# A change to a kernel

A Trainium2 kernel in Tile. Each change is traced through the code before it is run; then its result is given, and at the end why.

## The inputs

From the reference program:

~~~python
D_MODEL = 1024
BATCH = 1
SEQ = 256
DEPTH = 2
CHUNK = 64
QBLK = 128
A_HEADS = 4
A_DQK = 64
A_DV = 2 * A_DQK
B_HEADS = 4
B_DH = 128
C_HEADS = 4
C_DK = 128
C_DV = 256
ROPE_BASE = 10000.0
N_BRANCH = 3
D_FF = 2816
CONV_W = 3
LN_EPS = 1e-5
ALPHA = (2 * DEPTH) ** 0.25
BETA = (8 * DEPTH) ** -0.25
SPLITS = (A_HEADS * 2 * A_DQK, A_HEADS * 2 * A_DQK, A_HEADS * A_DV,
          B_HEADS * B_DH, B_HEADS * B_DH, B_HEADS * B_DH, B_HEADS,
          C_HEADS * C_DK, C_HEADS * C_DK, C_HEADS * C_DV, C_HEADS * C_DV,
          N_BRANCH * D_MODEL)
D_IN = int(sum(SPLITS))
SPLIT_IDX = tuple(int(v) for v in np.cumsum(SPLITS)[:-1])
N_MIXERS = 2
N_EVEN = (DEPTH + 1) // 2
N_ODD = DEPTH // 2
ALPHA_2 = (2.0 * DEPTH) ** 0.25
BETA_INIT = (8.0 * DEPTH) ** -0.25
GDN_K_HEADS = 4
GDN_V_HEADS = 8
GDN_HEAD_K = 128
GDN_HEAD_V = 128
GDN_KDIM = GDN_K_HEADS * GDN_HEAD_K
GDN_VDIM = GDN_V_HEADS * GDN_HEAD_V
GDN_CONV = 4
GDN_CHUNK = 64
GDN_QKV = 2 * GDN_KDIM + GDN_VDIM
def setup_inputs(seed=0):
    out = dict(first_inputs(seed))
    for name, value in second_inputs(seed + 1).items():
        if name != "x":
            out[name + "_2"] = value
    return out
def setup_inputs(seed=0):
    import zlib
    import numpy as np
    out = dict(_drawn_inputs(seed))
    spreads = {}
    factors = {'b_in': 4.112,
     'lam_q1': 43.81,
     'lam_k1': 5.207,
     'lam_q2': 8.0,
     'lam_k2': 5.32,
     'g_diff': 8.0,
     'g_ret': 8.0,
     'b_conv': 8.0,
     'a_norm_w_2': 18.332,
     'b_b_in_2': 5.057,
     'b_sinks_2': 8.0,
     'rel_bias_2': 3.052}
    for name, (base, spread) in spreads.items():
        noise = np.random.default_rng([zlib.crc32(name.encode()), seed]).standard_normal(out[name].shape)
        drawn = base * np.exp(spread * noise) if base else spread * noise
        out[name] = __import__('jax').numpy.asarray(drawn.astype(out[name].dtype))
    for name, factor in factors.items():
        out[name] = (out[name] * factor).astype(out[name].dtype)
    return out
~~~

## The kernel

This version passes the check below. Parts that the changes do not touch are left out, as marked.

~~~python
import math
from contextlib import ExitStack, contextmanager, nullcontext
import numpy as np
import concourse.bass as bass
from concourse import mybir
from concourse.masks import make_identity
F32 = mybir.dt.float32
F32R = mybir.dt.float32r
U32 = mybir.dt.uint32
I32 = mybir.dt.int32
AF = mybir.ActivationFunctionType
ALU = mybir.AluOpType
# ... lines 13 to 17 left out
class K:
    def __init__(self, ctx, tc, nraw=5, nhl=4, nunit=18):
# ... lines 20 to 23 left out
        self.raws, self.nraw = [], 0
# ... lines 25 to 30 left out
        self.raws.append((ctx.enter_context(tc.tile_pool(name="raw", bufs=nraw)), nraw))
# ... lines 32 to 40 left out
    def scope(self, ctx, nunit, nraw=0, nhl=0):
        tc = self.tc
        self.nunit = nunit
        self.raws, self.hls = self.raws[:1], self.hls[:1]
        if nraw:
            self.raws.append((ctx.enter_context(tc.tile_pool(name="raw2", bufs=nraw)), nraw))
        if nhl:
            self.hls.append((ctx.enter_context(tc.tile_pool(name="hl2", bufs=nhl)), nhl))
        self.act = ctx.enter_context(tc.tile_pool(name="act", bufs=1))
        self.sm = ctx.enter_context(tc.tile_pool(name="sm", bufs=2))
# ... lines 51 to 57 left out
    def behind(self, f):
        def g():
            with self.pinned(self.mark):
# ... lines 61 to 69 left out
    def unit(self, shape, name, dt=F32):
        n = int(np.prod(shape[1:]))
        t = self.act.tile([128, 1024], dt, tag="u", name=name, bufs=self.nunit)
        if len(shape) == 2:
            return t[:, :n]
        v = t[:, :n]
        if len(shape) == 3:
            return v.rearrange("p (a b) -> p a b", a=shape[1])
        return v.rearrange("p (a b c) -> p a b c", a=shape[1], b=shape[2])
# ... lines 79 to 83 left out
    def rawtile(self):
        t = self.rotate(self.raws, self.nraw)[0].tile([128, 2048], F32, tag="raw", name="raw")
        self.nraw += 1
        return t
    def load(self, src, k, n):
        t = self.rawtile()
        v = t[:, : k * n].rearrange("p (k n) -> p k n", k=k)
        self.last_load = self.nc.sync.dma_start(v, src)
        return v
    def split(self, raw, k, n):
# ... lines 94 to 100 left out
        if self.fresh > 2:
            for q in range(0, k, k // 2):
                qs = slice(q, q + k // 2)
                self.nc.scalar.activation(hv[:, qs], raw[:, qs], AF.Copy)
                with self.pinned(self.pow if self.fresh == 3 and q else None):
                    self.nc.gpsimd.tensor_tensor(lv[:, qs], raw[:, qs], hv[:, qs].bitcast(F32), op=ALU.subtract)
        else:
            with self.pinned(self.markA if self.fresh else None):
                self.nc.scalar.activation(hv, raw, AF.Copy)
            with self.pinned(self.mark if self.fresh else None):
# ... lines 111 to 133 left out
    def after(self, marks):
        with self.pinned(marks[0]), self.pinned(marks[1]):
# ... lines 136 to 138 left out
    def param(self, dst, src):
        if self.first_load is None:
            return self.nc.gpsimd.dma_start(dst, src)
        with self.pinned(self.first_load):
            return self.nc.sync.dma_start(dst, src)
    def pinned(self, ins):
        return self.tc.issue_after(ins.ins) if ins is not None else nullcontext()
# ... lines 146 to 148 left out
class Norm:
# ... lines 150 to 152 left out
    def half(self, c, t):
# ... lines 154 to 162 left out
        if t:
            with s.pinned(s.last_mm):
                self.transposes(0)
            self.affine(0)
            with s.pinned(last):
# ... lines 168 to 173 left out
        if t:
            with s.pinned(last):
# ... lines 176 to 263 left out
class Block1:
# ... lines 265 to 301 left out
    def brow(self, src):
        t = self.s.act.tile([128, 512], F32, tag="brow", name="brow", bufs=2)
        self.s.param(t, src.to_broadcast([128, 512]))
# ... lines 305 to 398 left out
    def lnrows(self, l, i):
        s, a = self.s, self.a
        g = s.unit([128, 1024], "lng")
        b = s.unit([128, 1024], "lnb")
        s.nc.gpsimd.dma_start(g, a["ln_g"][l, i:i + 1, :].to_broadcast([128, 1024]))
        s.nc.gpsimd.dma_start(b, a["ln_b"][l, i:i + 1, :].to_broadcast([128, 1024]))
# ... lines 405 to 413 left out
    def lam(self, l):
# ... lines 415 to 417 left out
        s.param(v, a["lam"][l:l + 1, :].to_broadcast([128, 256]))
        v = v.rearrange("p (m x d) -> p m x d", m=2, x=2)
        pr = s.sm.tile([128, 2, 64], F32, tag="lamp", name="lamp", bufs=1)
        with s.pinned(s.mark):
# ... lines 422 to 429 left out
    def mixer(self, l, xh, xl):
# ... lines 431 to 437 left out
        with s.pinned(s.mark):
            nc.vector.tensor_scalar(bTq, bT[:, 8:12], SQB, None, op0=ALU.mult)
        gd = A.tile([128, 512], F32, tag="gd", name="gd")
        s.param(gd, a["g_diff"][l:l + 1, :].to_broadcast([128, 512]))
        with s.pinned(s.mark):
# ... lines 443 to 642 left out
    def ev_rot(self, cT):
        s, nc = self.s, self.s.nc
        def ev(c, t, ps, b):
# ... lines 646 to 649 left out
            cb = self.cos[:, t, None, :].to_broadcast([128, 4, 64])
            sb = self.sin[:, t, None, :].to_broadcast([128, 4, 64])
# ... lines 652 to 730 left out
    def run(self, x, nxt):
# ... lines 732 to 762 left out
        s.first_load = s.last_load
# ... lines 764 to 827 left out
class Block2:
# ... lines 829 to 848 left out
    def lnrows(self, i, j):
# ... lines 850 to 853 left out
        else:
            g = s.unit([128, 1024], "lng")
            b = s.unit([128, 1024], "lnb")
        s.nc.gpsimd.dma_start(g, a["ln_g2"][i, j:j + 1, :].to_broadcast([128, 1024]))
        s.nc.gpsimd.dma_start(b, a["ln_b2"][i, j:j + 1, :].to_broadcast([128, 1024]))
        return g, b
    def resid(self, i, j, xh, xl, w, nk, x, transposed=True, mid=None, part=None):
# ... lines 861 to 884 left out
        with s.pinned(s.pow):
# ... lines 886 to 889 left out
        with s.pinned(s.markD):
            s.scale_rows(x[:, 1, :], g, b)
        return xT
    def gdn(self, xh, xl):
# ... lines 894 to 897 left out
        nc.gpsimd.dma_start(normw, a["gdn_norm"].to_broadcast([128, 128]))
# ... lines 899 to 901 left out
        def conv(i, dst):
            def ev(u):
# ... lines 904 to 920 left out
                for t in range(2):
                    nc.vector.tensor_tensor(vb[t][:, h0:h0 + 2, :], pt[:, t], bvs[:, t, h0:h0 + 2, None].to_broadcast([128, 2, 128]), op=ALU.mult)
# ... lines 923 to 939 left out
        def rep2(v):
            return v[:, :, :, None].to_broadcast([128, 2, 4, 2])
# ... lines 942 to 954 left out
        def rep4(v):
            return v[:, :, None, :].to_broadcast([128, 4, 2, 64])
# ... lines 957 to 965 left out
        for t in range(2):
            d = s.act.tile([128, 8, 64], F32, tag="tmp", name="dg", bufs=4)
            nc.vector.tensor_tensor(d, pf[t], gcum[:, t, :, None].to_broadcast([128, 8, 64]), op=ALU.subtract)
            nc.vector.scalar_tensor_tensor(A[:, t], d, -1.0, self.maskL[:, None, :].to_broadcast([128, 8, 64]), op0=ALU.mult, op1=ALU.add)
            nc.vector.tensor_tensor(QT[:, t], d, self.maskT[:, None, :].to_broadcast([128, 8, 64]), op=ALU.add)
# ... lines 971 to 975 left out
        for t in range(2):
            pk_ = inner(kT, t, "pkk")
            dg = s.act.tile([128, 4, 64], F32, tag="tmp", name="dgk", bufs=4)
            nc.vector.tensor_tensor(dg, pk_, self.eye[:, None, :].to_broadcast([128, 4, 64]), op=ALU.mult)
# ... lines 980 to 988 left out
        for t in range(2):
            ready = nc.vector.tensor_tensor(A[:, t], A[:, t], b2[:, t, :, None].to_broadcast([128, 8, 64]), op=ALU.mult)
        rk = rsqrt(ss)
        with s.pinned(ready):
# ... lines 993 to 997 left out
        for t in range(2):
# ... lines 999 to 1001 left out
            pb = pt[:, :, None, :].to_broadcast([128, 4, 2, 128])
            for dst, sc in ((nkb[t], nbe), (kd[t], egl)):
                sv = sc[:, t].rearrange("p (k r) -> p k r", r=2)[:, :, :, None].to_broadcast([128, 4, 2, 128])
                nc.vector.tensor_tensor(dst.rearrange("p (k r) d -> p k r d", r=2), sv, pb, op=ALU.mult)
        for i in (0, 1):
            with s.pinned(ready if i else None):
# ... lines 1008 to 1017 left out
        def ev_z(c, t, ps, _):
            v = zs[t][:, c * 512:(c + 1) * 512]
            nc.scalar.activation(v, ps, AF.Silu)
            nc.vector.scalar_tensor_tensor(v.rearrange("p (h d) -> p h d", h=4), v.rearrange("p (h d) -> p h d", h=4), 128.0 ** 0.5,
                                           normw[:, None, :].to_broadcast([128, 4, 128]), op0=ALU.mult, op1=ALU.mult)
        gemm_tok(s, xh, xl, lambda c: a["gdn_in_z"][c], 8, ev_z, [0])
        with s.pinned(s.last_mm):
# ... lines 1025 to 1047 left out
        def chunk(c):
# ... lines 1049 to 1052 left out
            if c < 3:
                sn = s.unit([128, 8, 128], "st")
                if c > 0:
                    nc.vector.tensor_tensor(sn, st, dl[:, c, :, None].to_broadcast([128, 8, 128]), op=ALU.mult)
# ... lines 1057 to 1073 left out
            if c > 0:
                for g in range(2):
# ... lines 1076 to 1079 left out
                    nc.vector.tensor_tensor(o[t][r, gr[g], :], p1[r], eg[r, t, gr[g], None].to_broadcast([64, 4, 128]), op=ALU.mult)
# ... lines 1081 to 1102 left out
        def norm(t):
            sq = sqs[t]
            for g in range(2):
                sv = sq[:, gr[g]]
                nc.vector.tensor_tensor(sv.rearrange("p (k r) -> p k r", r=2), sv.rearrange("p (k r) -> p k r", r=2),
                                        ep[:, t, 2 * g:2 * g + 2, None].to_broadcast([128, 2, 2]), op=ALU.add)
# ... lines 1109 to 1127 left out
    def gates(self, xh, xl):
# ... lines 1129 to 1137 left out
        nc.gpsimd.dma_start(par[:, 0, :], a["gdn_alog"].to_broadcast([128, 8]))
        nc.gpsimd.dma_start(par[:, 1, :], a["gdn_dt"].to_broadcast([128, 8]))
# ... lines 1140 to 1147 left out
        nc.vector.tensor_tensor(xx, z[:, :, 8:16], par[:, 1:2, :].to_broadcast([128, 2, 8]), op=ALU.add)
# ... lines 1149 to 1155 left out
        nc.vector.scalar_tensor_tensor(g, xx, -1.0, ea[:, None, :].to_broadcast([128, 2, 8]), op0=ALU.mult, op1=ALU.mult)
# ... lines 1157 to 1170 left out
        for t in range(2):
            rg = s.act.tile([128, 8, 64], F32, tag="tmp", name="rg", bufs=4)
            nc.vector.tensor_tensor(rg, self.tri64[:, None, :].to_broadcast([128, 8, 64]), g[:, t, :, None].to_broadcast([128, 8, 64]), op=ALU.mult)
# ... lines 1174 to 1177 left out
    def inverse_diag(self, A):
# ... lines 1179 to 1199 left out
        for j in range(31):
            n, w = 31 - j, j // 2 + 1
            tv = tmp[:, :n * w].rearrange("p (i k) -> p i k", i=n)
            g.tensor_tensor(tv, L[:, j + 1:, j:j + 1].to_broadcast([128, n, w]), X[:, j:j + 1, :w].to_broadcast([128, n, w]), op=ALU.mult)
# ... lines 1204 to 1253 left out
    def bias_table(self):
# ... lines 1255 to 1264 left out
        nc.gpsimd.dma_start(dr, tb[:, None, :].to_broadcast([16, 128, 384]))
# ... lines 1266 to 1272 left out
    def swa_params(self):
# ... lines 1274 to 1277 left out
        with s.pinned(s.mark):
            nc.vector.tensor_scalar(bq, bT[:, :8], 0.125, None, op0=ALU.mult)
        sink = s.xp.tile([128, 16], F32, name="sink")
        nc.gpsimd.dma_start(sink, a["sinks"].to_broadcast([128, 16]))
        nsink = s.xp.tile([128, 16], F32, name="nsink")
        with s.pinned(s.mark):
            nc.vector.tensor_scalar(nsink, sink, -1.0, None, op0=ALU.mult)
        self.swa_par = bT, bq, sink, nsink
    def swa(self, xh, xl, dr, fill):
# ... lines 1287 to 1310 left out
        with s.pinned(s.markA):
# ... lines 1312 to 1323 left out
        for i in range(10):
# ... lines 1325 to 1330 left out
            if i >= 2:
                with s.pinned(st[min(i, 7)]["last"]):
# ... lines 1333 to 1374 left out
    def values(self, c, v, yh, yl):
# ... lines 1376 to 1386 left out
        nc.vector.tensor_tensor(y.rearrange("p j m d -> p m j d"), po[:, :, :64].rearrange("p (m j) d -> p m j d", m=2),
                                sm.rearrange("p (m j) o -> p m j o", m=2).to_broadcast([128, 2, 2, 64]), op=ALU.mult)
# ... lines 1389 to 1419 left out
    same = (i[:, None] // 64) == (i[None] // 64)
# ... lines 1421 to 1442 left out
class Router:
# ... lines 1444 to 1469 left out
    def route(self):
# ... lines 1471 to 1481 left out
        idx = self.iota[:, None, :8].to_broadcast([128, 2, 8])
        nc.vector.tensor_tensor(s1, idx, mf[:, :, 0:1].to_broadcast([128, 2, 8]), op=ALU.is_equal)
        nc.vector.tensor_tensor(s2, idx, mf[:, :, 1:2].to_broadcast([128, 2, 8]), op=ALU.is_equal)
# ... lines 1485 to 1493 left out
        with s.pinned(last):
# ... lines 1495 to 1501 left out
            nc.vector.tensor_tensor(s1, s1, w[:, :, 2:3].to_broadcast([128, 2, 8]), op=ALU.mult)
            nc.vector.tensor_tensor(s2, s2, w[:, :, 3:4].to_broadcast([128, 2, 8]), op=ALU.mult)
            nc.vector.tensor_tensor(gate, s1, s2, op=ALU.add)
        s.mark = last
def moe(s, x, xT, a, out, router):
# ... lines 1507 to 1515 left out
    with s.pinned(router.copied):
# ... lines 1517 to 1523 left out
    def gather(es, base, then=None):
# ... lines 1525 to 1528 left out
                last = nc.vector.tensor_scalar(P[:, t, i, :], iota[:, 1:129], float(base), rk[:, t, er], op0=ALU.add, op1=ALU.is_equal)
        if then:
            with s.pinned(last):
                then()
        if base == 0 and CAP < 128:
            nc.vector.memset(P[:, :, :, CAP:].bitcast(F32), 0.0)
        xg = [[s.unit([128, 8, 128], "xg", F32R) for _ in range(2)] for _ in es]
        for q in range(2):
            for k0 in range(0, 8, 2):
                pt = s.ps.tile([128, 2, n, 128], F32, tag="ms", name="pg", bufs=3)
                for j in range(2):
                    for t in range(2):
                        nc.tensor.matmul(pt[:, j], xt[q][t][:, (k0 + j) * 128:(k0 + j + 1) * 128], P[:, t], start=(t == 0), stop=(t == 1))
                for i in range(n):
                    if q == 0:
                        nc.scalar.activation(xg[i][q][:, k0:k0 + 2, :], pt[:, :, i, :], AF.Copy)
                    else:
                        nc.vector.tensor_copy(xg[i][q][:, k0:k0 + 2, :], pt[:, :, i, :])
        PTs = []
        for i in range(n):
            pt = s.ps.tile([128, 2, 128], F32, tag="ms", name="ptT", bufs=3)
            for t in range(2):
                nc.tensor.transpose(pt[:, t, :], P[:, t, i, :].bitcast(F32), s.ident)
            PT = s.act.tile([128, 2, 128], F32R, tag="PT", name="PT", bufs=3)
            nc.scalar.activation(PT, pt, AF.Copy)
            PTs.append(PT)
        return [(xg[i], PTs[i]) for i in range(n)]
    def expert(e, er, xg, PT):
        xgh, xgl = xg
        dn = [s.ps.tile([128, 512], F32, tag="dn", name="dn", bufs=2) for h in range(2)]
        def down(c, hT):
            for h in range(2):
                r = s.load(w("moe_down", e, h)[:, c * 4:(c + 1) * 4, :], 4, 512)
                for k in range(4):
                    if k % 2 == 0:
                        wh, wl = s.split(r[:, k:k + 2], 2, 512)
                    s.mm3(dn[h], hT[:, 0, k, :], hT[:, 1, k, :], wh[:, k % 2, :], wl[:, k % 2, :], start=(c == 0 and k == 0), stop=(c == NCH - 1 and k == 3))
        pend = None
        for c in range(NCH):
            acts = []
            for nm in ("moe_gate", "moe_up"):
                pg = s.ps.tile([128, 512], F32, tag="mm", name="pg_" + nm, bufs=3)
                for p in range(2):
                    r = s.load(w(nm, e, c)[:, p * 4:(p + 1) * 4, :], 4, 512)
                    for k in range(4):
                        kk = p * 4 + k
                        if k % 2 == 0:
                            wh, wl = s.split(r[:, k:k + 2], 2, 512)
                        s.mm3(pg, xgh[:, kk, :], xgl[:, kk, :], wh[:, k % 2, :], wl[:, k % 2, :], start=(kk == 0), stop=(kk == 7))
                acts.append(pg)
            if pend is not None:
                down(*pend)
            hh = s.act.tile([128, 512], F32, tag="tmp", name="hh", bufs=4)
            nc.scalar.activation(hh, acts[0], AF.Silu)
            nc.vector.tensor_tensor(hh, hh, acts[1], op=ALU.mult)
            hT = s.unit([128, 2, 4, 128], "hT", F32R)
            pt = s.ps.tile([128, 4, 128], F32, tag="ms", name="pth", bufs=3)
            for j in range(4):
                nc.tensor.transpose(pt[:, j, :], hh[:, j * 128:(j + 1) * 128], s.ident)
            s.hilo(hT[:, 0], hT[:, 1], pt)
            pend = (c, hT)
        down(*pend)
        y = [s.unit([128, 2, 512], "ysb", F32R) for _ in range(2)]
        for h in range(2):
            s.hilo(y[0][:, h, :], y[1][:, h, :], dn[h])
        for h in range(2):
            for t in range(2):
                sp = s.ps.tile([128, 512], F32, tag="ms", name="sp", bufs=3)
                for q in range(2):
                    nc.tensor.matmul(sp, PT[:, t, :], y[q][:, h, :], start=(q == 0), stop=(q == 1))
                av = acc[t][:, h * 512:(h + 1) * 512]
                nc.vector.scalar_tensor_tensor(av, sp, gate[:, t, er], av, op0=ALU.mult, op1=ALU.add)
    NCH = 7
    def w(nm, e, c):
        if isinstance(e, int):
            return a[nm][e, c]
        return a[nm][bass.ds(e, 1), c].rearrange("o p k n -> (o p) k n")
    nxt = gather([slice(0, 1), slice(1, 2)], 0, low)
    for e in range(E):
        cur = nxt[e % 2]
        expert(e, slice(e, e + 1), *cur)
        if e % 2 and e < E - 1:
            nxt = gather([slice(e + 1, e + 2), slice(e + 2, e + 3)], 0)
    cnt = nc.values_load(cint[0:1, 0:1], min_val=0, max_val=256)
    with tc.If(cnt > CAP):
        with tc.For_i(0, E, 1) as ev:
            expert(ev, bass.ds(ev, 1), *gather([bass.ds(ev, 1)], CAP)[0])
    lng = s.unit([128, 1024], "lng")
    lnb = s.unit([128, 1024], "lnb")
    nc.sync.dma_start(lng, a["ln_g2"][1, 1:2, :].to_broadcast([128, 1024]))
    nc.sync.dma_start(lnb, a["ln_b2"][1, 1:2, :].to_broadcast([128, 1024]))
    for t in range(2):
        rt = acc[t]
        st = s.sm.tile([128, 2, 6], F32, tag="st", name="st")
        for h in range(2):
            nc.vector.bn_stats(st[:, h, :], rt[:, h * 512:(h + 1) * 512])
        mv = s.sm.tile([128, 2], F32, tag="mv", name="mv")
        nc.vector.bn_aggr(mv, st.rearrange("p a b -> p (a b)"))
        rs = s.sm.tile([128, 1], F32, tag="rs", name="rs")
        nc.vector.tensor_scalar_add(rs, mv[:, 1:2], EPS)
        nc.gpsimd.tensor_tensor(rs, rs, s.nhalf[:, :1], op=ALU.pow)
        hs = [slice(0, 512), slice(512, 1024)]
        for h in hs:
            nc.vector.scalar_tensor_tensor(rt[:, h], rt[:, h], mv[:, 0:1], lng[:, h], op0=ALU.subtract, op1=ALU.mult)
        for h in hs:
            nc.vector.scalar_tensor_tensor(rt[:, h], rt[:, h], rs, lnb[:, h], op0=ALU.mult, op1=ALU.add)
            nc.sync.dma_start(out[0, t * 128:(t + 1) * 128, h], rt[:, h])
def block(tc, a, out):
    nc = tc.nc
    with ExitStack() as ctx:
        s = K(ctx, tc)
        s.craw = s.xp.tile([128, 8], F32, name="craw")
        nc.sync.dma_start(s.craw, a["cT"])
        x = s.xp.tile([128, 2, 1024], F32, name="x")
        s.lnc2 = s.xp.tile([128, 2, 2, 2, 8], F32, name="lnc2")
        nc.gpsimd.dma_start(s.lnc2, a["lnc2"])
        with ExitStack() as c1:
            s.scope(c1, 18)
            b1 = Block1(s, a)
            T = b1.run(x, b1.lncols(1, 1))
            b2 = Block2(s, a)
            T, dr = b2.run1(x, T)
        with ExitStack() as c2:
            s.scope(c2, 13, nraw=5)
            router = Router(s, a)
            xT = b2.run2(x, T, dr, lambda f: router.logits(0, f))
            moe(s, x, xT, a, out, router)
def pack1(i):
    o = {}
    f = np.ascontiguousarray
    o["x"] = f(i["x"][0].reshape(2, 128, 1024).transpose(1, 0, 2))
    o["cT"] = f(i["c"][0].reshape(8, 128).T)
    o["cst"] = consts()
    o["w_ada"] = f(np.stack([pk(w) for w in i["w_ada"]]))
    o["b_ada"] = f(i["b_ada"])
    o["b_adaT"] = f(i["b_ada"].reshape(2, 48, 128).transpose(0, 2, 1))
    o["lnc"] = f(np.stack([i["ln_g"], i["ln_b"]], 2).reshape(2, 2, 2, 8, 128).transpose(4, 0, 1, 2, 3))
    o["lnc2"] = f(np.stack([i["ln_g_2"], i["ln_b_2"]], 2).reshape(2, 2, 2, 8, 128).transpose(4, 0, 1, 2, 3))
    w, b = i["w_in"], i["b_in"]
    T = np.r_[0:1024, 1536:2560]
    N = np.r_[1024:1536, 2560:3072, 3076:9220]
    o["w_in_T"] = f(np.stack([pk(w[l][:, T], 256) for l in range(2)]))
    o["w_in_N"] = f(np.stack([pk(w[l][:, N]) for l in range(2)]))
    o["w_bf"] = f(np.stack([w[l][:, 3072:3076].reshape(8, 128, 4).transpose(1, 0, 2) for l in range(2)]))
    o["b_in_T"] = f(b[:, T].reshape(2, 16, 128).transpose(0, 2, 1))
    o["b_in_N"] = f(b[:, N])
    o["b_bf"] = f(b[:, 3072:3076, None])
    o["lam"] = f(np.concatenate([i["lam_q1"], i["lam_k1"], i["lam_q2"], i["lam_k2"]], 1))
    for n in ("g_diff", "g_ret", "ln_g", "ln_b"):
        o[n] = f(i[n])
    for n in ("w_pa", "w_pb", "w_pc", "w_out", "w_down"):
        o[n] = f(np.stack([pk(w) for w in i[n]]))
    o["w_up"] = f(np.stack([pk(w, 256) for w in i["w_up"]]))
    o["conv"] = f(np.concatenate([i["w_conv"], i["b_conv"][:, None]], 1).reshape(2, 4, 22, 128).transpose(0, 3, 2, 1))
    return o
def pack2(i):
    o = {}
    f = np.ascontiguousarray
    o["cst2"] = consts2()
    o["cst3"] = consts3()
    w = i["a_w_in_2"][0]
    o["gdn_in_T"] = f(pk(w[:, :2048], 256))
    o["gdn_in_z"] = f(pk(w[:, 2048:3072]))
    o["gdn_in_ba"] = f(w[:, 3072:].reshape(8, 128, 16).transpose(1, 0, 2))
    o["gdn_conv"] = f(i["a_conv_w_2"][0].reshape(4, 16, 128).transpose(2, 1, 0))
    o["gdn_alog"] = f(i["a_a_log_2"])
    o["gdn_dt"] = f(i["a_dt_bias_2"])
    o["gdn_norm"] = f(i["a_norm_w_2"])
    o["gdn_out"] = f(pk(i["a_w_out_2"][0]))
    w, b = i["b_w_in_2"][0], i["b_b_in_2"][0]
    kd = np.r_[1024:1088, 1024:1088, 1088:1152, 1088:1152]
    o["swa_in_q"] = f(pk(w[:, :1024], 256))
    o["swa_in_k"] = f(pk(w[:, kd], 256)[0])
    o["swa_in_v"] = f(pk(w[:, 1152:], 128)[0])
    o["swa_b"] = f(np.concatenate([b[:1024], b[kd], b[1152:]]).reshape(11, 128).T)
    o["sinks"] = f(i["b_sinks_2"])
    o["swa_out"] = f(pk(i["b_w_out_2"][0]))
    o["rel_bias"] = f(i["rel_bias_2"])
    o["ffn_gate"] = f(pk(i["ffn_w_gate_2"][0], 256))
    o["ffn_up"] = f(pk(i["ffn_w_up_2"][0], 256))
    o["ffn_down"] = f(pk(i["ffn_w_down_2"][0]))
    o["moe_router"] = f(pk(i["moe_router_2"][0], 8)[0])
    o["moe_gate"] = f(np.stack([pk(q) for q in i["moe_w_gate_2"][0]]))
    o["moe_up"] = f(np.stack([pk(q) for q in i["moe_w_up_2"][0]]))
    o["moe_down"] = f(np.stack([pk(q) for q in i["moe_w_down_2"][0]]))
    o["ln_g2"] = f(i["ln_g_2"])
    o["ln_b2"] = f(i["ln_b_2"])
    return o
def kernel(**inputs):
    import concourse.bacc as _bacc
    import concourse.tile as _tile
    from concourse.bass_utils import run_bass_kernel_spmd as _run
    i = {k: np.asarray(v) for k, v in inputs.items()}
    arrays = {**pack1(i), **pack2(i)}
    nc = _bacc.Bacc("TRN2", target_bir_lowering=False, num_devices=1)
    a = {k: nc.dram_tensor(f"in_{k}_dram", v.shape, mybir.dt.from_np(v.dtype), kind="ExternalInput").ap()
         for k, v in arrays.items()}
    out = nc.dram_tensor("out_0_dram", (1, 256, 1024), F32, kind="ExternalOutput").ap()
    with _tile.TileContext(nc) as tc:
        block(tc, a, out)
    r = _run(nc, [{f"in_{k}_dram": v for k, v in arrays.items()}], core_ids=[0])
    return r.results[0]["out_0_dram"]
~~~

## The check

Each version is built for the chip and then run in the instruction-level simulator with its race detector on. The run must end, and the outputs must be finite and agree with the reference within bounds. A version can fail by a data race, a semaphore race, a deadlock, NaN or inf, wrong values, a read of memory that it has not written, or a refusal by the build. The simulator fills memory that was never written with NaN and refuses most reads of bytes that still belong to an earlier tile. Tile gives a tile its slot at its first write; tiles of one tag take their slots in the order in which the code first writes them, while other ready work may be reordered; a deadlock over slots is found when the kernel is built.

## Change 1, to the kernel above

~~~diff
--- before.py
+++ after.py
@@ -1609,14 +1609,15 @@
         expert(e, slice(e, e + 1), *cur)
         if e % 2 and e < E - 1:
             nxt = gather([slice(e + 1, e + 2), slice(e + 2, e + 3)], 0)
+    lng = s.unit([128, 1024], "lng")
+    lnb = s.unit([128, 1024], "lnb")
+    with s.pinned(s.last_load):
+        nc.sync.dma_start(lng, a["ln_g2"][1, 1:2, :].to_broadcast([128, 1024]))
+        nc.sync.dma_start(lnb, a["ln_b2"][1, 1:2, :].to_broadcast([128, 1024]))
     cnt = nc.values_load(cint[0:1, 0:1], min_val=0, max_val=256)
     with tc.If(cnt > CAP):
         with tc.For_i(0, E, 1) as ev:
             expert(ev, bass.ds(ev, 1), *gather([bass.ds(ev, 1)], CAP)[0])
-    lng = s.unit([128, 1024], "lng")
-    lnb = s.unit([128, 1024], "lnb")
-    nc.sync.dma_start(lng, a["ln_g2"][1, 1:2, :].to_broadcast([128, 1024]))
-    nc.sync.dma_start(lnb, a["ln_b2"][1, 1:2, :].to_broadcast([128, 1024]))
     for t in range(2):
         rt = acc[t]
         st = s.sm.tile([128, 2, 6], F32, tag="st", name="st")
~~~

### Trace

1. The diff has one hunk with two halves.
   - Added before `cnt = nc.values_load(...)`: the `lng` and `lnb` units (tag "u", `[128, 1024]` F32) and their two loads on `nc.sync`, now inside `s.pinned(s.last_load)`.
   - Removed after the `tc.If`: the same two allocations and the same two loads, unpinned.
   - Shapes, DRAM sources and names are unchanged. No PSUM bank or explicit semaphore is touched.

2. Slots of tag "u". The second scope is `s.scope(c2, 13, nraw=5)`, so `nunit=13` and the pool has 13 slots of 4 KiB per partition. Which units are live at the move? `acc[t]` is defined in lines left out; if it consists of two units, it holds 2 slots. `xt[q][t]` is read by every `gather`, the one in the `If` included; its tiles are four `[128, 1024]` operands, which would be 4 slots if they are units. The base is then 6.

3. Demand of the dynamic body, per trip of `For_i(0, E, 1)`. `gather` with one slice makes `xg = [[... for _ in range(2)] for _ in es]`, 2 units. `P` may be another tag; its line is left out. `expert` then makes `hT` per chunk c = 0..6. At c = 1, `down(*pend)` is traced before the new `hT` is made, so one `hT` suffices and two give overlap. At the end `y` takes 2 units, while `xg` has had its last reader in the c = 6 matmuls. Minimum: 2 `xg` + 1 `hT`, or 2 `y` after the last `down`. Peak need is about 3.

4. Is 13 exceeded with `lng` and `lnb` held across the `If`? 6 + 2 + 3 = 11, which fits. The static phase runs `gather` with two slices, 4 `xg` units, plus `hT` and `y`: 6 + 4 + 1 = 11 as the minimum. At the passing code's e = 1 to e = 2 boundary, the next 4 `xg` come after the release of the earlier ones in trace order.

5. Does first-write order create a slot cycle? The order on tag "u" becomes ..., `y` of e = 7 (`y[0]`, `y[1]`), `lng`, `lnb`, then the body's `xg`. The loads of `lng` and `lnb` need free slots. These come from earlier `xg` and `hT` units, whose readers are traced before and do not depend on `lng`. No earlier instruction waits on `lng`, so no cycle closes there.

6. The pin. `self.last_load = self.nc.sync.dma_start(v, src)` is set by every `load`. At the new place the last traced call is `r = s.load(w("moe_down", e, h)...)` of the last static expert, c = 6, h = 1, on `nc.sync`. `issue_after` adds a NoSync edge from each block instruction on that instruction's engine, and both loads are on `nc.sync`, so the edge applies. It points backwards to an instruction outside any loop.
   Could `last_load` be an instruction inside the `For_i`? The body is traced after the block, so no. The `raw` tile of that load waits for a rotating slot freed by earlier splits, which do not depend on `lng`. This edge closes without a cycle.

7. Crossing the `If`. The loads write before the conditional and the reads in the tail loop (`lng[:, h]`, `lnb[:, h]`) come after it. Tile tracks RAW through tile history, and the write is unconditional, so both paths have data. The loop's back edge resets semaphores after a drain and a barrier; a DMA pending at loop entry is a value Tile has to account for, as with the raw loads already issued ahead.

8. Does the loop body overwrite these tiles? Their last readers are in the tail, after the `If`, so their release depends on those and the body's units receive other slots. In the former code the reverse held: the body's units were released and `lng` could take them.

9. Slot accounting at the `If` once more. The scheduler treats the block as a discrete unit, so all slots the body needs must come from those free inside it: 13 − 2 (`lng`, `lnb`) − 6 = 5, if step 2's reading of the left-out lines holds. `xg` 2, `hT` 1 or 2, `y` 2: with releases between them, 5 covers even `xg` + `hT` + `y` undivided. If left-out units (`P` for instance, `[128, 2, n, 128]`) are also in tag "u", one more is taken per trip, and 3 + 1 still fits.

10. Data legality: an HBM row broadcast as a DMA source with repeated reads is allowed; the Trainium skill's DMA page says a source may repeat and a destination may not. Destination `[128, 1024]` names each byte once. Shapes match those before.

11. The reads of `lng` in `scalar_tensor_tensor` have SBUF operands starting at partition 0 as before. `mv`, `rs` and `st` are untouched.

12. Weighing: no race, unwritten read or cycle emerges. The riskiest access is the pair of units held across the `If`; step 9's count closes it, subject to left-out allocations. Forecast: the version passes.

Verdict before the run: it passes the check (chance of passing: 84 in 100).

### Result

The version deadlocked.

~~~text
DeadlockException: Deadlock detected!
Tile xg_23386 (needed by I-23370, BassTileConditionalBlock from kernel.py::1618) is waiting for a slot of tag 'u' of pool 'act' (bufs=13); only 4 of that tag's slots are held (by acc_14681, acc_14682, lnb_23353, lng_23352), but this control-flow block can't start until as many are free as its body uses.
If the tiles on a line above must be live at the same time, raise bufs= for their tag or give some of them another tag.
  line 1728, in kernel: with _tile.TileContext(nc) as tc:
~~~

## Trying a fix

The message sets 4 held slots of tag 'u' (`acc` twice, `lng`, `lnb`) against `bufs=13`, so 9 are free for the block. Its body makes 2 `xg` units, one `hT` in each of `NCH = 7` chunks and 2 `y`: 11 tiles. Beside the two `acc` alone, exactly 11 were free; moving `lng` and `lnb` before the `tc.If` takes two of those. The trace counted live tiles, about 3 at once, but the block is charged for what its body uses, very likely all 11 here. A repair that keeps both loads before the `tc.If` has to bring that use to 9 or less, or find 8 KiB per partition elsewhere, which the printed lines cannot vouch for. Only `pend` and the current chunk need an `hT`, so two alternating tiles suffice and no line of the change need go.

~~~diff
--- before.py
+++ after.py
@@ -1565,4 +1565,5 @@
                     s.mm3(dn[h], hT[:, 0, k, :], hT[:, 1, k, :], wh[:, k % 2, :], wl[:, k % 2, :], start=(c == 0 and k == 0), stop=(c == NCH - 1 and k == 3))
         pend = None
+        hTs = [s.unit([128, 2, 4, 128], "hT", F32R) for _ in range(2)]
         for c in range(NCH):
             acts = []
@@ -1582,5 +1583,5 @@
             nc.scalar.activation(hh, acts[0], AF.Silu)
             nc.vector.tensor_tensor(hh, hh, acts[1], op=ALU.mult)
-            hT = s.unit([128, 2, 4, 128], "hT", F32R)
+            hT = hTs[c % 2]
             pt = s.ps.tile([128, 4, 128], F32, tag="ms", name="pth", bufs=3)
             for j in range(4):
~~~

The body now makes 2 `xg`, 2 `hT` and 2 `y`, 6 slots against 9 free. Chunk c rewrites the tile whose last reader, `down` of chunk c - 2, is traced in iteration c - 1, so Tile orders the overwrite backwards only. A static pair needs at most 2 `acc`, 4 `xg`, 2 `hT` and 2 `y`, 10 of 13. No space is added. What remains is the block's charge on left-out tags, which the patch leaves alone. Chance of passing: 88 in 100.

The patched version passed the check.

The run confirms that two alternating `hT` tiles let the block start with `lng` and `lnb` loaded before it; the patched version was not run on a chip. It does not show the block's charge: "very likely all 11 here" remains a reading, as no message prints that count. The patch cures the fault and keeps the whole change, but chunk c's `hT` must now wait for `down` of chunk c - 2, in the static experts too.

## Why change 1 failed

The deciding rule comes from the message: the block "can't start until as many are free as its body uses". The slots of `lng` and `lnb` are freed only by reads in the tail, which comes after the block, so the block and the tail wait for each other. Before the change the pair was made after the `tc.If`, when the body's own slots had been released, and that order protected these lines.

On a chip. The build stops while the instructions are being ordered, so no program exists and nothing reaches a chip.

The trace in hindsight. Step 9 went wrong. It stated the right rule, that slots "must come from those free inside it", and then counted `hT` once in "5 covers even `xg` + `hT` + `y` undivided"; undivided, seven chunks make seven. Step 3 had already assumed "Peak need is about 3", and nothing checked that the block is charged no more than a best-case schedule needs. Step 4's "6 + 2 + 3 = 11, which fits" and step 12's forecast rest on the same minimum, and step 12's claim that no cycle emerges is false.

Step 2's base of 6 does not hold either: the message lists no `xt` tile among the held ones. Step 5 looked for a cycle only among earlier instructions ("No earlier instruction waits on `lng`") and never tested the block, which comes later. Step 8 saw that the body must use other slots, but not that this can starve it. The patched version makes the count small by making fewer tiles, not by relying on releases between them.

To carry over. When a tile's first write moves ahead of a `tc.If` whose body draws from the same tag, and its last read stays after it, count it as held for the whole block. Do not compare the slots left with the body's smallest possible live set: the block may ask for more, up to every unit the body makes. A shortfall against that larger count is a warning and not a proof; having the body make fewer tiles removes it.
